# A change to a kernel

A Trainium2 kernel in raw Bass. Each change is traced through the code before it is run; then its result is given, and at the end why.

## The inputs

From the reference program:

~~~python
D_MODEL = 2048
BATCH = 1
SEQ = 256
DEPTH = 1
CHUNK = 64
N_MEM = 256
MIX_WIDTH = D_MODEL
W_A = MIX_WIDTH // 2
G_A = 8
GA_DIM = W_A // G_A
SGU_BLOCK = 128
W_B = MIX_WIDTH - W_A
H_B = 8
DH_B = W_B // H_B
Q_BLOCK = 128
X_HEADS = 4
X_DH = D_MODEL // X_HEADS
D_FF = 5632
EPS = 1e-6
kernel_name = "hybrid_sgu_stickbreak_macaron_block"
_drawn_inputs = setup_inputs
def setup_inputs(seed: int = 0) -> dict:
    key = jax.random.key(seed)
    ks = jax.random.split(key, 32)
    f32 = jnp.float32
    def w(k, shape, fan_in):
        return jax.random.normal(k, shape, f32) * (fan_in ** -0.5)
    def gain(k, shape):
        return 1.0 + 0.05 * jax.random.normal(k, shape, f32)
    L = DEPTH
    return {
        "x": jax.random.normal(ks[0], (BATCH, SEQ, D_MODEL), f32),
        "mem": jax.random.normal(ks[1], (BATCH, N_MEM, D_MODEL), f32),
        "ffn1_norm": gain(ks[2], (L, D_MODEL)),
        "ffn1_w_in": w(ks[3], (L, D_MODEL, 2 * D_FF), D_MODEL),
        "ffn1_w_out": w(ks[4], (L, D_FF, D_MODEL), D_FF),
        "mix_norm": gain(ks[5], (L, D_MODEL)),
        "w_mix_in": w(ks[6], (L, D_MODEL, 2 * W_A + 3 * W_B), D_MODEL),
        "ln_v_gain": gain(ks[7], (L, W_A)),
        "ln_v_bias": 0.02 * jax.random.normal(ks[8], (L, W_A), f32),
        "spatial_w": w(ks[9], (L, G_A, SGU_BLOCK, SGU_BLOCK), SGU_BLOCK),
        "spatial_b": 1.0 + 0.1 * jax.random.normal(ks[10], (L, G_A, SGU_BLOCK), f32),
        "gnorm_a": gain(ks[11], (L, W_A)),
        "gnorm_b": gain(ks[12], (L, W_B)),
        "w_mix_out": w(ks[13], (L, MIX_WIDTH, D_MODEL), MIX_WIDTH),
        "cross_norm": gain(ks[14], (L, D_MODEL)),
        "mem_norm": gain(ks[15], (L, D_MODEL)),
        "w_cq": w(ks[16], (L, D_MODEL, D_MODEL), D_MODEL),
        "w_ckv": w(ks[17], (L, D_MODEL, 2 * D_MODEL), D_MODEL),
        "w_co": w(ks[18], (L, D_MODEL, D_MODEL), D_MODEL),
        "ffn2_norm": gain(ks[19], (L, D_MODEL)),
        "ffn2_w_in": w(ks[20], (L, D_MODEL, 2 * D_FF), D_MODEL),
        "ffn2_w_out": w(ks[21], (L, D_FF, D_MODEL), D_FF),
        "final_norm": gain(ks[22], (D_MODEL,)),
    }
def setup_inputs(seed=0):
    import zlib
    import numpy as np
    out = dict(_drawn_inputs(seed))
    spreads = {}
    factors = {'ln_v_gain': 3.582,
     'ln_v_bias': 8.0,
     'cross_norm': 8.0,
     'mem_norm': 8.0,
     'ffn2_norm': 4.025}
    for name, (base, spread) in spreads.items():
        noise = np.random.default_rng([zlib.crc32(name.encode()), seed]).standard_normal(out[name].shape)
        drawn = base * np.exp(spread * noise) if base else spread * noise
        out[name] = __import__('jax').numpy.asarray(drawn.astype(out[name].dtype))
    for name, factor in factors.items():
        out[name] = (out[name] * factor).astype(out[name].dtype)
    return out
~~~

## The kernel

This version passes the check below. Parts that the changes do not touch are left out, as marked.

~~~python
from contextlib import ExitStack
import concourse.bass as bass
from concourse import mybir
from concourse.alu_op_type import AluOpType as ALU
P = 128
D = 2048
TOK = 256
FF = 5632
W_GROUP = 1024
HEADS_B = 8
EPS = 1e-6
CH = 512
NT = TOK // P
UK = 2
RING = 4
DC = D // CH
KT = D // P
U8 = KT // UK
FKT = FF // P
U22 = FKT // UK
WARM = 8
FJ = FF // CH
OUT_SCALE = float(D) ** -0.5
PAIR = 2 * U8
FAST = 3
def pair_order():
    plain = [(0, u) for u in range(FAST, U8)] + [(1, u) for u in range(FAST, U8)]
    order = []
    for s in range(FAST):
        order += [("fast", s), ("fast", s)] + plain[:2]
        plain = plain[2:]
    return order + plain
PAIR_ORDER = pair_order()
FAST_AT = [PAIR_ORDER.index(("fast", s)) for s in range(FAST)]
# ... lines 35 to 43 stand in the diff
CKV = MIX_IN + 10 * U8
MIX_OUT = CKV + 2 * DC * U8
CQ = MIX_OUT + DC * U8
CO = CQ + DC * U8
FFN2_IN = CO + DC * U8
FFN2_OUT = FFN2_IN + 2 * FJ * U8
# ... lines 50 to 52 left out
FILLS = [("x", U8), ("hid1", FJ), ("h1", DC), ("ya0", 1), ("ya1", 1), ("yb0", 1), ("yb1", 1),
         ("h2", DC)] + [(f"cq{k}", 1) for k in range(DC)] + [("h3", DC), ("hid2", FJ)]
PE_FILLS = [("h2", 1)]
TURNS = [("hid1", FJ), ("h1", DC), ("qk", 4), ("ya0", 1), ("ya1", 1), ("ck0", 1), ("yb0", 1),
# ... lines 57 to 61 left out
AUX += ["s0", "pt0", "o0", "s1", "pt1", "o1", "s2", "pt2", "o2", "s3", "pt3", "o3"]
# ... lines 63 to 75 left out
def number(order, name, k=0):
    n = 0
    for other, count in order:
        if other == name:
            return n + k
        n += count
    raise KeyError(name)
def split_number(name, k=0):
    return number(FILLS, name, k)
# ... lines 85 to 111 left out
def encoder_block(nc, x, x_cols, mem, mem_cols, first_cols, ws_cols, ffn1_w_in, ffn1_w_out, w_mix_in,
# ... lines 113 to 119 left out
    with ctx:
        def sb(name, shape, dt=f32, scope=ctx):
            return scope.enter_context(nc.sbuf_tensor(name, shape, dt))
        def sem(name):
            return ctx.enter_context(nc.semaphore(name))
# ... lines 125 to 138 left out
        first_exp = sb("first_exp", [P, 1])
        sb("gap", [P, 14])
        with ExitStack() as early:
# ... lines 142 to 144 left out
            mix_hi = [sb(f"mix_hi{s}", [P, 3, P], f32r, early) for s in range(FAST)]
# ... lines 146 to 148 left out
        a_hi = sb("a_hi", [P, KT, TOK], f32r)
        a_lo = sb("a_lo", [P, KT, TOK], f32r)
        b_hi = sb("b_hi", [P, KT, TOK], f32r)
        b_lo = sb("b_lo", [P, KT, TOK], f32r)
        raw = sb("raw", [P, RING, UK, CH])
        w_hi = sb("w_hi", [P, RING, UK, CH], f32r)
# ... lines 155 to 159 left out
        ones = sb("ones", [P, P])
# ... lines 161 to 206 left out
        def k_hi(head):
            return a_hi[:, 4 * head:4 * head + 4]
        def v_hi(head):
            return a_lo[:, 4 * head:4 * head + 4].rearrange("p (m b) n -> p m (b n)", m=NT)
        final_gain = row_gain[:].rearrange("p a n -> p (a n)").rearrange("p (a n) -> p a n", a=1)
        acc = ctx.enter_context(nc.psum_tensor("acc", [P, 2 * NT, CH], f32))
        tp = ctx.enter_context(nc.psum_tensor("tp", [P, 4, TOK], f32))
        aux = ctx.enter_context(nc.psum_tensor("aux", [P, 2, CH], f32))
# ... lines 215 to 217 left out
        sum_p6, sum_p7 = aux[:, 0], aux[:, 1]
        stage4 = stage[:].rearrange("p t (a n) -> p (t a) n", a=2)
# ... lines 220 to 223 left out
        w_used = sem("w_used")
# ... lines 225 to 227 left out
        turned = sem("turned")
        t_hi = sem("t_hi")
        t_read = sem("t_read")
# ... lines 231 to 296 left out
        out_stored = sem("out_stored")
        mix_ready = sem("mix_ready")
        mix_hi_done = sem("mix_hi_done")
        mix_lo_done = sem("mix_lo_done")
        t1_done = sem("t1_done")
        t2_done = sem("t2_done")
# ... lines 303 to 309 stand in the diff
        gate_added = sem("gate_added")
        gate_read = sem("gate_read")
        up_read = sem("up_read")
        h_back = sem("h_back")
        act_self = sem("act_self")
        dve_self = sem("dve_self")
# ... lines 316 to 319 left out
        silus = {FFN1_IN: 0, FFN2_IN: FJ}
        fast_pairs = {FFN1_IN: 0, FFN2_IN: FJ - 1}
        def fast_count(base, j, s):
            return FAST * fast_pairs[base] - FAST + s + FAST * j
        def fast_done(base):
            return base + PAIR * (FJ - 1) + FAST_END
        def loads_of(base, j, p):
            return 16 * (slot_loads(base, p % RING) + p // RING + rate(p, PAIR) * j) + 16
        @block.sync
        def _(eng):
# ... lines 330 to 339 left out
            def send(turn, src, ready, count):
                eng.wait_ge(ready, count)
                eng.dma_start(bounce[bass.ds(turn, 1)].rearrange("a (t p) n -> p (a t) n", p=P), src
                              ).then_inc(sent, 16)
            def fetch(turn, first=False):
                eng.wait_ge(sent, 16 * turn + 16)
                if not first:
                    eng.wait_ge(turned, turn)
                for q in range(4):
                    eng.dma_start(xs[32 * q:32 * q + 32],
                                  bounce[bass.ds(turn, 1), :, q * P:(q + 1) * P].rearrange(
                                      "a (b j) n -> j (a b) n", j=32)).then_inc(fetched, 16)
            def chunk(w, index, base, after_long=False, late=None, early=None, first=False, last=None,
                      before=None):
                for u in range(U8):
                    for turn, at in ((late, 0), (early, 2)):
                        if turn and u == at:
                            send(*turn)
                        if turn and u == at + 2:
                            fetch(*turn[:1], first)
# ... lines 360 to 367 left out
            def load_x_t(u):
                eng.dma_start(x_t[:, UK * u:UK * u + UK], x_cols[:, UK * u:UK * u + UK]
# ... lines 370 to 374 left out
            def ffn_in(w, base, hid, late=None, last=None):
                if base == FFN1_IN:
# ... lines 377 to 388 left out
                with eng.Fori(1, FJ) as j:
                    for p in range(PAIR):
                        if p == SEND_AT:
                            send(number(TURNS, hid) - 1 + j, stage[:], hid_done, silus[base] + j)
                        if p == FETCH_AT:
                            fetch(number(TURNS, hid) - 1 + j, first=base == FFN1_IN)
                        load(w, PAIR * j + p, base + PAIR * j, p)
            def h_again(in_base, q):
                if in_base == FFN1_IN:
                    load_x(q)
                    return
                turn = number(TURNS, "h3", q)
                eng.dma_start(h[:, :, q * CH:(q + 1) * CH],
                              bounce[turn:turn + 1].rearrange("a (t p) n -> p (a t) n", p=P)).then_inc(h_back, 16)
            def ffn_out(w, base, hid, in_base, name):
                for u in range(U22):
                    if u == RING:
                        eng.wait_ge(w_used, fast_done(in_base))
                    if RING <= u < RING + DC:
                        h_again(in_base, u - RING)
                    if u == U8:
                        send(number(TURNS, hid, FJ - 1), stage[:], hid_done, silus[in_base] + FJ)
                    if u == U8 + 2:
                        fetch(number(TURNS, hid, FJ - 1))
# ... lines 413 to 472 left out
        def _(eng):
# ... lines 474 to 478 left out
            eng.memset(ones[:], 1.0).then_inc(ones_set, 1)
# ... lines 480 to 512 left out
            eng.wait_ge(w_used, fast_done(FFN1_IN))
# ... lines 514 to 518 left out
            eng.wait_ge(w_used, MIX_IN)
            eng.wait_ge(turned, number(TURNS, "h1", DC - 1) + 1)
# ... lines 521 to 534 left out
            for j in range(4):
                eng.wait_ge(exp_done, j + 1)
                for lo in (0, 2 * P):
                    blk = ex[:, :, lo:lo + P]
# ... lines 539 to 545 left out
            eng.wait_ge(w_used, fast_done(FFN2_IN))
# ... lines 547 to 555 left out
        def _(eng):
# ... lines 557 to 561 left out
            def split(base, n, u, length=U8, after_long=False, wait=True):
                loads = slot_loads(base, u % RING) + u // RING + rate(u, length) * n
                eng.wait_ge(w_loaded[u % RING], 16 * loads + 16)
                if wait:
                    eng.wait_ge(w_used, base + length * n + (u - ring_distance(u, after_long) + 1))
                eng.activation(w_hi[:, u % RING], raw[:, u % RING], ACT.Copy).then_inc(w_hi_done, 1)
            def fill_hi(ready, count, dst, gain=None, src=tp[:]):
                eng.wait_ge(ready, count)
                if gain is None:
                    eng.activation(dst, src, ACT.Copy).then_inc(t_hi, 1)
                    return
                for i in range(4):
                    last = eng.activation(dst[:, i], tp[:, i], ACT.Copy,
                                          scale=gains[:, bass.ds(gain + i, 1)])
                last.then_inc(t_hi, 1)
            def x_hi(u):
                eng.wait_ge(x_t_in[u], 16)
                for k in range(UK * u, UK * u + UK):
                    last = eng.activation(a_hi[:, k], x_t[:, k], ACT.Copy,
# ... lines 581 to 583 left out
            def mem_part_hi(q):
                eng.wait_ge(mem_t_in[q], 16)
                for k in range(4 * q, 4 * q + 4):
                    last = eng.activation(b_hi[:, k], mem_t[:, k], ACT.Copy,
# ... lines 588 to 590 left out
            def squares(name, n, src):
                if name != "x" or n > 0:
                    eng.wait_ge(sq_done, number(SQUARES, name) + n)
                for t in range(NT):
# ... lines 595 to 597 left out
                    eng.activation(junk[:], src[:, t], ACT.Square, scale=OUT_SCALE if name == "out" else 1.0,
# ... lines 599 to 603 left out
            def to_stage(first, acc_at, rs, free, count):
                eng.wait_ge(w_used, first + U8)
                eng.wait_ge(free, count)
                for t in range(NT):
                    last = eng.activation(stage[:, t], acc[:, NT * acc_at + t], ACT.Copy,
                                          scale=rstd[:, stat(rs), t:t + 1])
                last.then_inc(staged, 1)
            def mix_parts_hi(base, s, hi, used):
                eng.wait_ge(mix_ready, FAST * (fast_pairs[base] > 0) + s + 1)
                eng.activation(mix_hi[s][:], stage4[:, 2:4].rearrange("p a (b n) -> p (a b) n", b=2)[:, 0:3],
                               ACT.Copy)
                eng.wait_ge(w_used, base + used)
                eng.activation(hi[:, UK * s, P:TOK], stage4[:, 3, P:TOK], ACT.Copy).then_inc(mix_hi_done, 1)
            def ffn_in(base, rs, first, hid, first_hi):
                def silu(gate_used):
                    eng.wait_ge(stat_out, stat(rs) + 1)
                    eng.wait_ge(w_used, gate_used)
                    eng.wait_ge(mix_lo_done, FAST * (fast_pairs[base] > 0) + FAST)
                    for t in range(NT):
                        last = eng.activation(stage[:, t], acc[:, t], ACT.Silu,
                                              scale=rstd[:, stat(rs), t:t + 1])
                    last.then_inc(silu_done, 1)
                def fast_hi(j, s):
                    p = FAST_AT[s]
                    eng.wait_ge(t1_done, fast_count(base, j, s) + 1)
                    split(base, j, p, PAIR)
# ... lines 630 to 648 stand in the diff
                    for t in range(NT):
                        last = eng.activation(stage[:, t], stage[:, t], ACT.Silu,
                                              scale=rstd[:, stat(rs), t:t + 1])
                    last.then_inc(silu_done, 1)
                    split(base, j, PAIR - 1, PAIR)
                first(silu)
# ... lines 655 to 658 left out
            def ffn_out(base, hid, name, h_hi, gain):
                for u in range(U22):
                    split(base, 0, u, U22)
                    if u == U8 + 1:
                        fill_hi(turned, number(TURNS, hid, FJ - 1) + 1, hid_hi[:, FKT - KT - 4:FKT - KT])
                with eng.Fori(1, DC) as n:
                    for u in range(U22):
# ... lines 666 to 669 left out
                        if u == U8 + 1 and h_hi is not None:
                            fill_hi(turned, number(TURNS, name) + n,
# ... lines 672 to 676 left out
            eng.activation(nmax[:, 0:1], ones[:, 0:1], ACT.Copy).then_inc(act_self, 1)
            steps[0] += 1
            def first_pair_of_x(silu):
                for p in range(2 * U8):
                    if p == 0:
# ... lines 682 to 685 left out
                        eng.activation(a_hi[:, 1], x_t[:, 1], ACT.Copy,
# ... lines 687 to 695 left out
                        eng.wait_ge(w_loaded[p], 16)
                        eng.activation(w_hi[:, p, 1], raw[:, p, 1], ACT.Copy).then_inc(w_hi_done, 1)
                        continue
                    split(FFN1_IN, p // U8, p % U8, wait=p >= RING)
                    if 10 <= p < 10 + DC:
# ... lines 701 to 708 stand in the diff
            eng.wait_ge(other_gains_in, 16)
            ffn_out(FFN1_OUT, "hid1", "h1", a_hi, GAIN_AT["mix_norm"])
            def gelu(c, done):
                eng.wait_ge(w_used, done)
                for t in range(NT):
                    last = eng.activation(uv[:, t, MIX_COLS[c]:MIX_COLS[c] + CH], acc[:, NT * (c % 2) + t],
                                          ACT.Gelu_apprx_tanh, scale=rstd[:, stat("h1"), t:t + 1])
                last.then_inc(gelu_done, 1)
            for c in range(10):
                first = MIX_IN + U8 * c
                for u in range(U8):
# ... lines 720 to 750 left out
                    if u == 2 and c == 1:
                        fill_hi(turned, number(TURNS, "h1", 3) + 1, a_hi[:, 3 * 4:4 * 4],
                                GAIN_AT["mix_norm"] + 3 * 4)
            for c in range(2 * DC):
                first = CKV + U8 * c
                for u in range(U8):
                    split(CKV, c, u)
                    if u == 2 and c == 0:
                        eng.activation(first_exp[:], ones[:, 0:1], ACT.Exp)
                    if u == 0 and c == 0:
                        eng.activation(tri_r[:], tri[:], ACT.Copy).then_inc(sums_ready, 1)
                        eng.activation(ones_r[:], ones[:], ACT.Copy).then_inc(sums_ready, 1)
# ... lines 763 to 765 left out
                    if (c, u) in Y_AT:
                        q = Y_AT.index((c, u))
                        fill_hi(turned, number(TURNS, Y_FILLS[q]) + 1, a_hi[:, 4 * q:4 * q + 4], Y_GAINS[q])
# ... lines 769 to 775 left out
                    if u == 5 and c < 4:
# ... lines 777 to 779 left out
                        eng.activation(sp[:], sp[:], ACT.Ln, bias=ones[:, 0:1]).then_inc(log_done, 1)
# ... lines 781 to 786 left out
            def turned_h2_hi(n):
                fill_hi(turned, number(TURNS, "h2", n) + 1, b_hi[:, 4 * n:4 * n + 4],
# ... lines 789 to 804 left out
            def keys_hi(head):
                eng.wait_ge(w_used, CQ)
                eng.wait_ge(turned, number(TURNS, f"ck{head}") + 1)
                eng.activation(k_hi(head), mem_k[:, 4 * head:4 * head + 4], ACT.Copy).then_inc(k_hi_done, 1)
            def values_hi(head):
                eng.wait_ge(w_used, CQ)
# ... lines 811 to 813 left out
            def queries_hi(head):
                if head:
                    eng.wait_ge(aux_full, AUX.index(f"s{head - 1}") + 1)
                fill_hi(turned, number(TURNS, f"cq{head}") + 1, q_hi[:])
# ... lines 818 to 820 left out
            def head_out_hi(head):
                eng.wait_ge(aux_full, AUX.index(f"o{head}") + 1)
                eng.activation(a_hi[:, 4 * head:4 * head + 4], aux4, ACT.Copy).then_inc(o_hi, 1)
            for c in range(DC):
                for u in range(U8):
# ... lines 826 to 847 left out
                    if u == 6 and c == 0:
                        fill_hi(t_full, number(PE_FILLS, "h2") + 1, b_hi[:, 3 * 4:4 * 4],
                                GAIN_AT["cross_norm"] + 3 * 4)
            def turned_h3_hi(k):
                fill_hi(turned, number(TURNS, "h3", k) + 1, b_hi[:, 4 * k:4 * k + 4],
# ... lines 853 to 882 left out
            def first_pair_of_h3(silu):
                for p in range(2 * U8):
                    split(FFN2_IN, p // U8, p % U8)
                    if (DC, p) in H3_AT:
                        turned_h3_hi(H3_AT.index((DC, p)))
                    if p == 4:
# ... lines 889 to 896 stand in the diff
            ffn_out(FFN2_OUT, "hid2", "out", None, None)
            def last_square(t, count, cols):
                eng.wait_ge(last_done, count)
                if t:
                    eng.wait_ge(last_sq, 1)
                eng.activation(junk[:, cols], h[:, t, slice(D - CH + cols.start, D - CH + cols.stop)],
# ... lines 903 to 906 left out
            for n in range(DC):
                if n == DC - 1:
                    eng.wait_ge(last_scaled, 1)
                src = stage[:, 0] if n == DC - 1 else h[:, 0, n * CH:(n + 1) * CH]
                eng.activation(h[:, 0, n * CH:(n + 1) * CH], src, ACT.Copy,
# ... lines 912 to 918 left out
        def _(eng):
# ... lines 920 to 928 left out
            def fill_lo(split_fill, dst, hi, gain=None, src=tp[:]):
                eng.wait_ge(t_hi, split_fill + 1)
                if gain is None:
                    eng.tensor_tensor(dst, src, hi.bitcast(f32), ALU.subtract).then_inc(t_read, 1)
                    return
                for i in range(4):
                    last = eng.scalar_tensor_tensor(
                        out=dst[:, i], in0=tp[:, i], scalar=gains[:, bass.ds(gain + i, 1)],
                        in1=hi[:, i].bitcast(f32), op0=ALU.mult, op1=ALU.subtract)
                last.then_inc(t_read, 1)
            def x_lo(u):
                eng.wait_ge(t_hi, split_number("x", u) + 1)
                for k in range(UK * u, UK * u + UK):
                    g = GAIN_AT["ffn1_norm"] + k
                    last = eng.scalar_tensor_tensor(
                        out=a_lo[:, k], in0=x_t[:, k], scalar=gains[:, g:g + 1],
                        in1=a_hi[:, k].bitcast(f32), op0=ALU.mult, op1=ALU.subtract)
                last.then_inc(t_read, 1)
            def mem_part_lo(q):
                eng.wait_ge(mem_hi, q + 1)
                for k in range(4 * q, 4 * q + 4):
                    g = GAIN_AT["mem_norm"] + k
                    last = eng.scalar_tensor_tensor(
                        out=b_lo[:, k], in0=mem_t[:, k], scalar=gains[:, g:g + 1],
                        in1=b_hi[:, k].bitcast(f32), op0=ALU.mult, op1=ALU.subtract)
                last.then_inc(mem_lo, 1)
            def turn(k, dst):
                eng.wait_ge(fetched, 64 * k + 64)
                eng.transpose(dst.rearrange("p k (b j) -> p b k j", j=32),
                              xs.rearrange("p b (k i) -> p b k i", i=32)).then_inc(turned, 1)
            def turn_fill(name, n, k):
                eng.wait_ge(t_read, number(FILLS, name) + n)
                turn(k, tp[:])
            def residual(done, acc_at, n, scale=1.0):
                eng.wait_ge(w_used, done)
                cols = h[:, :, bass.ds(CH * n, CH)]
                eng.scalar_tensor_tensor(out=cols, in0=acc[:, bass.ds(NT * acc_at, NT), :], scalar=scale,
# ... lines 966 to 973 left out
            def values(done, acc_at, rs, dst):
                eng.wait_ge(w_used, done)
                for t in range(NT):
                    last = eng.tensor_scalar(dst[:, t], acc[:, NT * acc_at + t],
                                             rstd[:, stat(rs), t:t + 1], None, ALU.mult)
                last.then_inc(val_done, 1)
            def mix_parts(s, hi, lo):
                whole = stage4[:, 0:2].rearrange("p a (b n) -> p (a b) n", b=2)
                parts = stage4[:, 2:4].rearrange("p a (b n) -> p (a b) n", b=2)
                chain(eng.tensor_tensor(stage4[:, 0:2], hi[:, UK * s:UK * s + UK].bitcast(f32),
                                        lo[:, UK * s:UK * s + UK].bitcast(f32), ALU.add))
                chain(eng.tensor_tensor(parts[:, 0:2], whole[:, 1:2].broadcast_to([P, 2, P]), whole[:, 0::3],
                                        ALU.subtract))
                chain(eng.tensor_tensor(parts[:, 2], parts[:, 1], whole[:, 0], ALU.subtract))
                eng.tensor_tensor(parts[:, 3], parts[:, 2], whole[:, 2], ALU.add).then_inc(mix_ready, 1)
            def mix_parts_lo(base, s, hi, lo):
                eng.wait_ge(mix_hi_done, FAST * (fast_pairs[base] > 0) + s + 1)
                parts = stage4[:, 2:4].rearrange("p a (b n) -> p (a b) n", b=2)
                eng.tensor_tensor(mix_lo[s][:], parts[:, 0:3], mix_hi[s][:].bitcast(f32), ALU.subtract)
                eng.tensor_tensor(lo[:, UK * s, P:TOK], parts[:, 3], hi[:, UK * s, P:TOK].bitcast(f32),
                                  ALU.subtract).then_inc(mix_lo_done, 1)
            def ffn_in(base, rs, first, hid, first_hi, first_lo):
                def up_drained(j):
                    eng.wait_ge(gate_read, silus[base] + 1 + j)
                    eng.wait_ge(w_used, base + PAIR + PAIR * j)
                    eng.tensor_tensor(shared[:], acc[:, NT:2 * NT], shared[:], ALU.subtract).then_inc(up_read, 1)
# ... lines 1000 to 1007 left out
                def weight_sums(j, s):
                    p = FAST_AT[s]
                    r = p % RING
                    count = fast_count(base, j, s) + 1
# ... lines 1012 to 1014 left out
                    if s:
                        eng.wait_ge(t_lo_done, count - 1)
# ... lines 1017 to 1022 left out
                def unit_lo(j, p):
                    split(p, base + PAIR * j + p)
                def fast_lo(j, s):
                    weight_sums(j, s)
                    unit_lo(j, FAST_AT[s])
                    unit_lo(j, FAST_AT[s] + 1)
                    eng.wait_ge(t_hi_done, fast_count(base, j, s) + 1)
                    eng.tensor_tensor(t_lo_part[:], t_raw[:], t_hi_part[:].bitcast(f32), ALU.subtract
                                      ).then_inc(t_lo_done, 1)
                def pair(j, hi, lo):
# ... lines 1033 to 1056 stand in the diff
                    unit_lo(j, PAIR - 2)
                    eng.wait_ge(gate_added, done)
                    p5 = sum_p5.rearrange("p (a n) -> p a n", a=1).broadcast_to([P, NT, CH])
                    eng.tensor_tensor(shared[:], shared[:], p5, ALU.subtract).then_inc(gate_read, 1)
# ... lines 1061 to 1068 stand in the diff
                    pair(j, hid_hi[:, bass.ds(4 * j - 4 - KT, 4), :],
                         hid_lo[:, bass.ds(4 * j - 4 - KT, 4), :])
                return up_drained, hidden
            def ffn_out(base, hidden, hid, name, hi, lo, gain):
                for u in range(U22):
                    split(u, base + u)
# ... lines 1075 to 1078 left out
                    if u == U8:
                        turn_fill(hid, FJ - 1, number(TURNS, hid, FJ - 1))
                    if u == U8 + 1:
                        fill_lo(split_number(hid, FJ - 1), hid_lo[:, FKT - KT - 4:FKT - KT],
# ... lines 1083 to 1089 left out
                with eng.Fori(1, DC) as n:
                    for u in range(U22):
                        split(u, base + U22 * n + u)
                        if u == 3:
                            eng.wait_ge(w_used, base + U22 * n)
                            if hi is not None:
                                eng.wait_ge(sent, 16 * number(TURNS, hid, FJ - 1) + 16 * n)
                            else:
                                eng.wait_ge(sent, 16 * number(TURNS, hid, FJ - 1) + 16)
                            eng.scalar_tensor_tensor(
                                out=stage[:], in0=acc[:, bass.ds(NT * ((n - 1) % 2), NT), :], scalar=0.5,
                                in1=h[:, :, bass.ds(CH * n - CH, CH)], op0=ALU.mult, op1=ALU.add
                                ).then_inc(res_done, 1)
                        if u == 5:
                            eng.wait_ge(res_done, number(RESIDUAL, name) + n)
                            cols = h[:, :, bass.ds(CH * n - CH, CH)]
                            if hi is not None:
                                eng.tensor_scalar(cols, stage[:], 1.0, None, ALU.mult)
                            for t in range(NT if hi is None else 0):
                                eng.tensor_tensor(cols[:, t:t + 1], stage[:, t:t + 1],
                                                  final_gain[:, :, bass.ds(CH * n - CH, CH)], ALU.mult)
                        if u == U8 and hi is not None:
                            turn_fill(name, n - 1, number(TURNS, name) - 1 + n)
                        if u == U8 + 1 and hi is not None:
                            fill_lo(split_number(name) - 1 + n, lo[:, bass.ds(4 * n - 4, 4), :],
                                    hi[:, bass.ds(4 * n - 4, 4), :], gain - 4 + 4 * n)
            eng.wait_ge(gains_in, 16)
            eng.sem_inc(res_done, 1)
            def first_pair_of_x():
                for p in range(2 * U8):
                    if p == 0:
                        eng.tensor_scalar(a_hi[:, 0], first_x, gains[:, FIRST_GAIN:FIRST_GAIN + 1], None, ALU.mult
                                          ).then_inc(first_x_hi, 1)
                        for k, src, ready in ((0, first_x, first_x_hi), (1, x_t[:, 1], t_hi)):
                            eng.wait_ge(ready, 1)
                            eng.scalar_tensor_tensor(
                                out=a_lo[:, k], in0=src, scalar=gains[:, FIRST_GAIN + k:FIRST_GAIN + k + 1],
                                in1=a_hi[:, k].bitcast(f32), op0=ALU.mult, op1=ALU.subtract
                                ).then_inc((first_lo, t_read)[k], 1)
# ... lines 1129 to 1136 left out
                        eng.tensor_tensor(w_lo[:, p, 0], raw[:, p, 0], w_hi[:, p, 0].bitcast(f32),
                                          ALU.subtract).then_inc(first_lo, 1)
                        eng.wait_ge(w_hi_done, p + 1)
                        eng.tensor_tensor(w_lo[:, p, 1], raw[:, p, 1], w_hi[:, p, 1].bitcast(f32),
                                          ALU.subtract).then_inc(w_lo_done, 1)
                        continue
# ... lines 1143 to 1153 stand in the diff
            ffn_out(FFN1_OUT, hidden, "hid1", "h1", a_hi, a_lo, GAIN_AT["mix_norm"])
            def normalise_v(half):
                v = uv[:, :, W_GROUP + half * CH:W_GROUP + (half + 1) * CH]
                k = stat(f"ln{half}")
                eng.wait_ge(gelu_done, half + 1)
                for t in range(NT):
# ... lines 1160 to 1190 left out
            for c in range(10):
                first = MIX_IN + U8 * c
                for u in range(U8):
# ... lines 1194 to 1230 left out
                    if u == 2 and c == 1:
                        fill_lo(split_number("h1", 3), a_lo[:, 12:16], a_hi[:, 12:16],
# ... lines 1233 to 1236 left out
                    if u == 0 and 6 <= c <= 9:
                        at = (0, HEADS_B, 4, HEADS_B + 4)[c - 6]
                        turn(number(TURNS, "qk", c - 6), qk_t[:, at:at + 4])
# ... lines 1240 to 1250 left out
            for c in range(2 * DC):
                first = CKV + U8 * c
                for u in range(U8):
# ... lines 1254 to 1283 left out
                    if u == 3 and 1 <= c <= 4:
                        eng.wait_ge(aux_full, AUX.index(f"av{c - 1}") + 1)
                        mixed = aux[:, 0].rearrange("p (a t d) -> p a t d", a=2, t=NT)
# ... lines 1287 to 1352 left out
            def head_out_lo(head):
                eng.wait_ge(o_hi, head + 1)
                g = 4 * head
                eng.tensor_tensor(a_lo[:, g:g + 4], aux4, a_hi[:, g:g + 4].bitcast(f32), ALU.subtract
                                  ).then_inc(aux_read, 1)
            def turn_q(head):
                turn_fill(f"cq{head}", 0, number(TURNS, f"cq{head}"))
                fill_lo(split_number(f"cq{head}"), q_lo[:], q_hi[:])
            for c in range(DC):
                first = CQ + U8 * c
                for u in range(U8):
# ... lines 1364 to 1384 left out
                    if u == 6 and c == 0:
                        mean_square("h2", DC, D)
                        fill_lo(split_number("h2", 3), b_lo[:, 12:16], b_hi[:, 12:16],
                                GAIN_AT["cross_norm"] + 12)
            def turned_h3(c, u):
# ... lines 1390 to 1392 left out
                if (c, u) in H3_AT:
                    k = H3_AT.index((c, u))
                    fill_lo(split_number("h3", k), b_lo[:, 4 * k:4 * k + 4],
                            b_hi[:, 4 * k:4 * k + 4], GAIN_AT["ffn2_norm"] + 4 * k)
# ... lines 1397 to 1422 left out
            def first_pair_of_h3():
                for p in range(2 * U8):
                    split(p % U8, FFN2_IN + p)
                    if p < U8:
                        turned_h3(DC, p)
                    if p == 3:
                        residual(FFN2_IN, 1, DC - 1)
                    if p == 6:
                        mean_square("h3", DC, D)
                    if p == 9:
                        turn_fill("h3", DC - 1, number(TURNS, "h3", DC - 1))
# ... lines 1434 to 1444 stand in the diff
            def last_residual(t, cols):
                c = h[:, t, slice(D - CH + cols.start, D - CH + cols.stop)]
                eng.scalar_tensor_tensor(out=c, in0=acc[:, NT + t, cols], scalar=0.5, in1=c, op0=ALU.mult,
                                         op1=ALU.add).then_inc(last_done, 1)
            def last_mean(t, parts):
                eng.wait_ge(sq_done, number(SQUARES, "out", DC - 2) + 1)
# ... lines 1451 to 1482 left out
        def _(eng):
            def products(unit, slot, k_of, acc_at, start, stop):
                eng.wait_ge(w_lo_done, unit + 1)
                for i in range(UK):
                    x_hi, x_lo = k_of(i)
                    for t in range(NT):
                        dst = acc[:, bass.ds(NT * acc_at + t, 1), :]
# ... lines 1490 to 1493 left out
                        last = eng.matmul(dst, x_lo[:, rows], w_hi[:, slot, i], start=False,
                                          stop=stop and i == UK - 1)
                last.then_inc(w_used, 1)
            def unit_d(first, u, hi, lo, acc_at):
                products(first + u, u % RING,
                         lambda i: (hi[:, UK * u + i], lo[:, UK * u + i]), acc_at, u == 0, u == U8 - 1)
# ... lines 1500 to 1504 left out
            def ffn_in(base, hi, lo, first):
                def three(dst, x, w, start, stop):
                    eng.matmul(dst, x[0], w[0], start=start, stop=False)
                    eng.matmul(dst, x[0], w[1], start=False, stop=False)
                    return eng.matmul(dst, x[1], w[0], start=False, stop=stop)
                def block_of(k, t):
                    rows = slice(t * P, (t + 1) * P)
                    return hi[:, k, rows], lo[:, k, rows]
                def ring_block(p, i):
                    return w_hi[:, p % RING, i], w_lo[:, p % RING, i]
                def sum_block(i):
                    return t_hi_part[:, i], t_lo_part[:, i]
                def fast(j, s):
                    p = FAST_AT[s]
                    unit = base + PAIR * j + p
                    start, stop = s == 0, s == FAST - 1
                    s3, s1, s2 = [(mix_hi[s][:, i], mix_lo[s][:, i]) for i in range(3)]
# ... lines 1522 to 1536 stand in the diff
                    for i in range(UK):
                        for t in range(NT):
                            start = p == UP_START and i == 0 and t == 1
                            stop = u == U8 - 1 and i == UK - 1
                            last = three(acc[:, NT * side + t], block_of(UK * u + i, t), ring_block(p, i), start, stop)
                    last.then_inc(w_used, 1)
                first()
                eng.wait_ge(silu_done, silus[base] + 1)
                eng.wait_ge(mix_lo_done, FAST * (fast_pairs[base] > 0) + FAST)
                with eng.Fori(1, FJ) as j:
                    eng.wait_ge(gate_read, silus[base] + j)
                    for p in range(PAIR):
                        if p in FAST_AT:
                            fast(j, FAST_AT.index(p))
                        elif PAIR_ORDER[p][0] != "fast":
                            plain(j, p)
            def ffn_out(base, in_base, hi, lo, hid, name):
                def k_tile(k):
                    return (hi[:, k], lo[:, k]) if k < KT else (hid_hi[:, k - KT], hid_lo[:, k - KT])
                def unit(n, u, acc_at):
                    products(base + U22 * n + u, u % RING, lambda i: k_tile(UK * u + i), acc_at,
                             u == 0, u == U22 - 1)
                eng.wait_ge(gate_read, silus[in_base] + FJ)
                eng.wait_ge(t_read, number(FILLS, hid, FJ - 2) + 1)
                for u in range(U22):
                    if u == U22 - 2:
                        eng.wait_ge(t_read, number(FILLS, hid, FJ - 1) + 1)
# ... lines 1564 to 1574 left out
                for t in range(NT):
                    rows = slice(t * P, (t + 1) * P)
                    dst = acc[:, NT * (n % 2) + t]
                    def last_products(tiles, cols, to, start=False, stop=False):
                        for k in tiles:
                            u, i = k // UK, k % UK
# ... lines 1581 to 1590 left out
                    if t < NT - 1:
                        last_products(range(FKT - RING * UK, FKT), slice(0, CH), dst, stop=True
# ... lines 1593 to 1595 left out
                    last_products(range(FKT - RING * UK, FKT - LAST_HALVED), slice(0, CH), dst)
# ... lines 1597 to 1601 left out
            def fill_h(name, res, n):
                eng.wait_ge(res_done, number(RESIDUAL, res, n) + 1)
                eng.wait_ge(t_read, number(FILLS, name, n))
                fill(lambda k, t: h[:, t, CH * n + k * P:CH * n + (k + 1) * P])
            eng.wait_ge(ones_set, 1)
            for _ in range(WARM):
                eng.matmul(aux[:, 0, 0:P], ones[:], ones[:], start=True, stop=True)
            eng.wait_ge(consts, 2)
            def by_part(p, tiles, x_hi_in, w_hi_in, x_lo_in, w_lo_in):
                side, u = FIRST_PAIR[p]
                def part(x, w, start=False):
                    for k in tiles:
                        for t in range(NT):
                            last = eng.matmul(acc[:, NT * side + t], x[:, k, t * P:(t + 1) * P],
                                              w[:, p % RING, k - UK * u], start=start and k == 0, stop=False)
# ... lines 1617 to 1619 left out
                part(a_hi, w_hi, start=True)
                eng.wait_ge(*x_lo_in)
                part(a_lo, w_hi)
                eng.wait_ge(*w_lo_in)
                return part(a_hi, w_lo)
            def first_pair_of_x():
                by_part(0, [0], (first_x_hi, 1), (first_hi, 1), (first_lo, 1), (first_lo, 2))
                by_part(0, [1], (t_hi, 1), (w_hi_done, 1), (t_read, 1), (w_lo_done, 1)).then_inc(w_used, 1)
                for p in range(1, 2 * U8):
                    side, u = FIRST_PAIR[p]
                    if p < HALVED:
                        x_hi_in, x_lo_in = (t_hi, u + 1), (t_read, u + 1)
                        by_part(p, [UK * u], x_hi_in, (first_hi, 1 + p), x_lo_in, (first_lo, 2 + p))
                        by_part(p, [UK * u + 1], x_hi_in, (w_hi_done, p + 1), x_lo_in, (w_lo_done, p + 1)
                                ).then_inc(w_used, 1)
                        continue
                    if p < 6:
                        by_part(p, [UK * u, UK * u + 1], (t_hi, u + 1), (w_hi_done, p + 1), (t_read, u + 1),
                                (w_lo_done, p + 1)).then_inc(w_used, 1)
                        continue
                    eng.wait_ge(t_read, number(FILLS, "x", u) + 1)
                    products(FFN1_IN + p, p % RING,
                             lambda i: (a_hi[:, UK * u + i], a_lo[:, UK * u + i]), side, False, u == U8 - 1)
            ffn_in(FFN1_IN, a_hi, a_lo, first_pair_of_x)
            ffn_out(FFN1_OUT, FFN1_IN, b_hi, b_lo, "hid1", "h1")
            def head_pair(base, hi, lo, name):
                for pos, (c, u) in enumerate(HEAD_PAIR):
                    if u == 0:
                        eng.wait_ge(res_done, number(RESIDUAL, name, 2 + c) + 1)
                    if u % 2 == 0 and c == 0:
                        eng.wait_ge(t_read, number(FILLS, name, u // 2) + 1)
# ... lines 1651 to 1676 left out
            for c in range(2 * DC):
# ... lines 1678 to 1682 left out
                for u in range(U8):
# ... lines 1684 to 1686 left out
                    if u == 1 and c < 4:
                        if c % 2 == 0:
                            eng.wait_ge(turned, number(TURNS, "qk", 3) + 1)
# ... lines 1690 to 1710 left out
                    if u == 7 and c < 4:
# ... lines 1712 to 1714 left out
                        mixed = aux[:, 0].rearrange("p (a t d) -> p a t d", a=2, t=NT)
# ... lines 1716 to 1724 left out
            for c in range(DC):
# ... lines 1726 to 1730 left out
                for u in range(U8):
                    if c == 0 and u % 2 == 0:
                        eng.wait_ge(t_read, number(FILLS, Y_FILLS[u // 2]) + 1)
                    unit_d(first, u, a_hi, a_lo, c % 2)
            def scores(head):
                eng.wait_ge(t_hi, split_number(f"cq{head}") + 1)
                eng.wait_ge(k_lo_done, head + 1)
                eng.wait_ge(aux_read, AUX.index(f"s{head}"))
                for t in range(NT):
# ... lines 1740 to 1743 left out
                    if t == 0:
                        eng.wait_ge(t_read, number(FILLS, f"cq{head}") + 1)
# ... lines 1746 to 1771 left out
            for c in range(DC):
# ... lines 1773 to 1777 left out
                for u in range(U8):
                    if c == 0 and u % 2 == 0:
                        eng.wait_ge(t_read, number(FILLS, "h2", u // 2) + 1)
# ... lines 1781 to 1811 left out
def lay_out(inputs):
    import numpy as np
    turned = np.arange(CH).reshape(4, 4, 32).transpose(1, 0, 2).reshape(-1)
# ... lines 1815 to 1883 left out
~~~

## The check

Each version is built for the chip and then run in the instruction-level simulator with its race detector on. The run must end, and the outputs must be finite and agree with the reference within bounds. A version can fail by a data race, a semaphore race, a deadlock, NaN or inf, wrong values, a read of memory that it has not written, or a refusal by the build. The simulator fills memory that was never written with NaN and refuses most reads of bytes that still belong to an earlier tile.

## Change 1, to the kernel above

~~~diff
--- before.py
+++ after.py
@@ -35,9 +35,10 @@
 FAST_END = FAST_AT[-1] + 2
 GATE_END = PAIR_ORDER.index((0, U8 - 1)) + 1
 UP_START = PAIR_ORDER.index((1, FAST))
-SEND_AT = 7
-MIX_AT = [10, 12, 14][-FAST:]
-FETCH_AT = 10
+SEND_AT = 12
+FETCH_AT = 14
+X_MIX_AT = [5, 7, 9]
+H3_MIX_AT = [9, 11, 13]
 FFN1_IN = 0
 FFN1_OUT = FFN1_IN + 2 * FJ * U8
 MIX_IN = FFN1_OUT + DC * U22
@@ -303,7 +304,6 @@
         t_summed = sem("t_summed")
         t_hi_done = sem("t_hi_done")
         t_lo_done = sem("t_lo_done")
-        t_used = sem("t_used")
         p1_copied = sem("p1_copied")
         p6_added = sem("p6_added")
         p7_added = sem("p7_added")
@@ -630,19 +630,18 @@
                     split(base, j, p + 1, PAIR)
                     eng.wait_ge(t_summed, fast_count(base, j, s) + 1)
                     if s:
-                        eng.wait_ge(t_used, fast_count(base, j, s))
+                        eng.wait_ge(w_used, base + PAIR * j + FAST_AT[s - 1] + 2)
                     eng.activation(t_hi_part[:], t_raw[:], ACT.Copy).then_inc(t_hi_done, 1)
                 def pair(j, hid_dst):
                     for s in range(FAST):
                         fast_hi(j, s)
                         split(base, j, FAST_AT[s] + 2, PAIR)
-                        if s == FAST - 1:
-                            fill_hi(turned, number(TURNS, hid) + j, hid_dst, src=stage4)
                         split(base, j, FAST_AT[s] + 3, PAIR)
                     for p in range(4 * FAST, PAIR - 3):
                         split(base, j, p, PAIR)
                     eng.wait_ge(w_used, base + PAIR * j + FAST_END)
                     eng.activation(copy_p1, sum_p1, ACT.Copy).then_inc(p1_copied, 1)
+                    fill_hi(turned, number(TURNS, hid) + j, hid_dst, src=stage4)
                     split(base, j, PAIR - 3, PAIR)
                     split(base, j, PAIR - 2, PAIR)
                     eng.wait_ge(gate_added, fast_pairs[base] + j)
@@ -701,8 +700,10 @@
                         q = p - 10
                         eng.wait_ge(x_in[q], 16)
                         squares("x", q, h[:, :, q * CH:(q + 1) * CH])
-                    if p - 1 in MIX_AT:
-                        s = MIX_AT.index(p - 1)
+                    if p == 14:
+                        eng.activation(first_exp[:], ones[:, 0:1], ACT.Silu)
+                    if p - 1 in X_MIX_AT:
+                        s = X_MIX_AT.index(p - 1)
                         mix_parts_hi(FFN1_IN, s, a_hi, FIRST_PAIR.index((1, s)) + 1)
                 silu(FFN1_IN + FIRST_PAIR.index((0, U8 - 1)) + 1)
             ffn_in(FFN1_IN, "x", first_pair_of_x, "hid1", b_hi)
@@ -889,8 +890,10 @@
                         residual_squares("h3", DC - 1)
                     if p == 10:
                         turned_h3_hi(DC - 1)
-                    if p - 1 in MIX_AT:
-                        s = MIX_AT.index(p - 1)
+                    if p == 6:
+                        eng.activation(first_exp[:], ones[:, 0:1], ACT.Silu)
+                    if p - 1 in H3_MIX_AT:
+                        s = H3_MIX_AT.index(p - 1)
                         mix_parts_hi(FFN2_IN, s, b_hi, HEAD_PAIR.index((1, s)) + 1)
                 silu(FFN2_IN + HEAD_END)
             ffn_in(FFN2_IN, "h3", first_pair_of_h3, "hid2", a_hi)
@@ -1033,24 +1036,23 @@
                     done = fast_pairs[base] + j
                     for s in range(FAST):
                         fast_lo(j, s)
-                        if s == FAST - 1:
-                            turn(number(TURNS, hid) - 1 + j, stage4)
                         unit_lo(j, FAST_AT[s] + 2)
                         if s == 0:
                             up_drained(j - 1)
-                        if s == FAST - 1:
-                            fill_lo(split_number(hid) - 1 + j, lo, hi, src=stage4)
                         unit_lo(j, FAST_AT[s] + 3)
-                        if s == 0:
+                        if s == 1:
                             hidden(j - 1)
                     for p in range(4 * FAST, PAIR - 3):
                         unit_lo(j, p)
+                    turn(number(TURNS, hid) - 1 + j, stage4)
                     eng.wait_ge(p1_copied, done)
                     eng.tensor_tensor(shared[:, 0], sum_p6, copy_p1, ALU.add).then_inc(p6_added, 1)
+                    fill_lo(split_number(hid) - 1 + j, lo, hi, src=stage4)
                     unit_lo(j, PAIR - 3)
                     eng.wait_ge(p6_added, done)
                     eng.tensor_tensor(shared[:, 1], shared[:, 0], sum_p7, ALU.subtract).then_inc(p7_added, 1)
                     eng.wait_ge(w_used, base + PAIR * j + GATE_END)
+                    eng.wait_ge(t_read, number(FILLS, hid) + j)
                     eng.tensor_tensor(stage[:, 0], acc[:, 0], copy_p1, ALU.add)
                     eng.wait_ge(p7_added, done)
                     eng.tensor_tensor(stage[:, 1], acc[:, 1], shared[:, 1], ALU.add).then_inc(gate_added, 1)
@@ -1061,8 +1063,6 @@
                     unit_lo(j, PAIR - 1)
                 first()
                 eng.sem_inc(gate_read, 1)
-                mixed = (a_hi, a_lo) if base == FFN1_IN else (b_hi, b_lo)
-                mix_parts_lo(base, MIX_AT.index(PAIR - 2), *mixed)
                 with eng.Fori(1, DC + 1) as j:
                     pair(j, first_hi[:, bass.ds(4 * j - 4, 4), :], first_lo[:, bass.ds(4 * j - 4, 4), :])
                 with eng.Fori(DC + 1, FJ) as j:
@@ -1143,11 +1143,11 @@
                     split(p, p)
                     if p == 10 + DC:
                         mean_square("x", DC, D)
-                    if p - 2 in MIX_AT:
-                        mix_parts_lo(FFN1_IN, MIX_AT.index(p - 2), a_hi, a_lo)
-                    if p in MIX_AT:
-                        mix_parts(MIX_AT.index(p), a_hi, a_lo)
-                    if p == 8:
+                    if p - 2 in X_MIX_AT:
+                        mix_parts_lo(FFN1_IN, X_MIX_AT.index(p - 2), a_hi, a_lo)
+                    if p in X_MIX_AT:
+                        mix_parts(X_MIX_AT.index(p), a_hi, a_lo)
+                    if p == 4:
                         chain(eng.memset(shared[:], 0.0))
             hidden = ffn_in(FFN1_IN, "x", first_pair_of_x, "hid1", b_hi, b_lo)
             eng.wait_ge(other_gains_in, 16)
@@ -1434,11 +1434,11 @@
                     if p == 10:
                         fill_lo(split_number("h3", 3), b_lo[:, 12:16], b_hi[:, 12:16],
                                 GAIN_AT["ffn2_norm"] + 12)
-                    if p - 2 in MIX_AT:
-                        mix_parts_lo(FFN2_IN, MIX_AT.index(p - 2), b_hi, b_lo)
-                    if p in MIX_AT:
-                        mix_parts(MIX_AT.index(p), b_hi, b_lo)
-                    if p == 8:
+                    if p - 2 in H3_MIX_AT:
+                        mix_parts_lo(FFN2_IN, H3_MIX_AT.index(p - 2), b_hi, b_lo)
+                    if p in H3_MIX_AT:
+                        mix_parts(H3_MIX_AT.index(p), b_hi, b_lo)
+                    if p == 4:
                         chain(eng.memset(shared[:], 0.0))
             hidden = ffn_in(FFN2_IN, "h3", first_pair_of_h3, "hid2", a_hi, a_lo)
             ffn_out(FFN2_OUT, hidden, "hid2", "out", None, None, None)
@@ -1522,15 +1522,15 @@
                     eng.wait_ge(w_lo_done, unit + 1)
                     three(sum_p1, block_of(UK * s, 0), ring_block(p, 1), start, stop)
                     three(sum_p5, s1, ring_block(p, 0), start, stop).then_inc(w_used, 1)
-                    eng.wait_ge(t_lo_done, fast_count(base, j, s) + 1)
-                    three(sum_p7, s3, sum_block(0), start, stop)
-                    three(sum_p6, s2, sum_block(1), start, stop)
-                    three(acc[:, 1], block_of(UK * s + 1, 1), sum_block(2), start, False).then_inc(t_used, 1)
                     eng.wait_ge(w_lo_done, unit + 2)
                     three(acc[:, 0], block_of(UK * s + 1, 0), ring_block(p + 1, 0), start, False)
                     if s == 0:
                         eng.wait_ge(up_read, silus[base] + j)
-                    three(acc[:, NT], block_of(UK * s, 1), ring_block(p + 1, 1), start, False).then_inc(w_used, 1)
+                    three(acc[:, NT], block_of(UK * s, 1), ring_block(p + 1, 1), start, False)
+                    eng.wait_ge(t_lo_done, fast_count(base, j, s) + 1)
+                    three(sum_p7, s3, sum_block(0), start, stop)
+                    three(sum_p6, s2, sum_block(1), start, stop)
+                    three(acc[:, 1], block_of(UK * s + 1, 1), sum_block(2), start, False).then_inc(w_used, 1)
                 def plain(j, p):
                     side, u = PAIR_ORDER[p]
                     eng.wait_ge(w_lo_done, base + PAIR * j + p + 1)
~~~

### Trace

1. Hunks in order.
- Constants: `SEND_AT` 7→12, `FETCH_AT` 10→14, `MIX_AT` split into `X_MIX_AT` and `H3_MIX_AT`.
- Semaphore `t_used` removed.
- ACT `fast_hi`: the guard on `t_hi_part` becomes a `w_used` wait.
- ACT `pair`: `fill_hi` from `stage4` moves behind `copy_p1`.
- ACT first pairs: dummy Silu into `first_exp`, new mix positions.
- DVE `pair`: `turn` and `fill_lo` move behind unit 12, `hidden` moves to s=1, new `t_read` wait before writing `stage[:, 0]`.
- DVE `ffn_in`: trailing `mix_parts_lo` removed.
- DVE first pairs: new mix positions, `shared` memset at p=4.
- PE `fast`: the three sum products go last; the second `w_used` increment covers them.

2. Constants. `PAIR`=16. The order is fast at 0,1; (0,3),(0,4) at 2,3; fast 4,5; (0,5),(0,6) at 6,7; fast 8,9; (0,7) at 10; (1,3)..(1,7) at 11..15. So `FAST_AT`=[0,4,8], `FAST_END`=10, `GATE_END`=11, `UP_START`=11. The middle loop `range(12, 13)` holds p=12 only.

3. Is `t_hi_part` still protected? At s=1 ACT waits `w_used` >= base+16j+0+2, the increment on the last matmul of fast 0, which reads `sum_block(2)`. At s=2 the count is base+16j+6. TensorE matmuls complete in program order, so the earlier sum products are covered too. At s=0 there is no wait, but `split(base, j, 1, PAIR)` reuses the slot of the previous trip's unit 13, beyond unit 9. `t_lo_part` is written after `t_hi_done`, hence after the same wait. Protected.

4. Can the delayed second `w_used` stall anything? Fast 0 needs `t_lo_done`, produced in `fast_lo(j, 0)` after units 0 and 1 and `t_hi_done`. ACT produces that after splits 0 and 1, which wait only on units of the previous trip. The `up_read` wait needs `up_drained(j-1)`, placed after DVE unit 2; unit 2 needs ACT split 2, which waits for the previous unit 14. Nothing there needs the current unit 1. Splits 4 and 5 need units 0 and 1 released; `t_lo_done` for s=0 precedes them on DVE. No cycle. The counts for j=1: PE waits `up_read` silus+1, and `up_drained(0)` supplies it.

5. PSUM starts after the reordering. `acc[:, 0]`, `acc[:, 1]` and `acc[:, NT]` each get their start matmul at s=0, before plain unit 2. `acc[:, NT]` stays behind `up_read`. `acc[:, 3]` starts at p=11. The gate banks are guarded by `gate_read` at the top of the trip. `copy_p1` waits `w_used` 10, which now includes `sum_p6` and `sum_p7` products; DVE reads those after `p1_copied`. No engine reads a bank still being written by those products.

6. Send, fetch and turn. SP issues loads 8..11, then `send` before load 12. It waits `hid_done` silus+j, from `hidden(j-1)` after DVE unit 7. Units up to 7 need no load beyond 7. Loads 12 and 13 need slots of units 8 and 9; then comes the fetch, then load 14. DVE needs `fetched` only after unit 12. ACT also reaches unit 12 without load 14. No cycle at j=1, at j=5 (where the destination changes) or at j=10.

7. Does the `turn` overwrite `stage` while the send reads it? `fetch` waits `sent` 16*turn+16, and `turn` waits `fetched` 64k+64, so the send has landed. For FFN1 `first` is true and the wait on `turned` is skipped; is `xs` then overwritten under the previous transpose? The fetch follows `sent`, which follows `hid_done`, from a DVE instruction after the previous turn on a strict FIFO engine. That orders it.

8. `stage` afterwards. ACT `fill_hi` waits `turned` number+j; turn k=number-1+j supplies that count. `fill_lo` waits `t_hi` split+1, so both the turn's write and the ACT read are finished. The new `t_read` wait is number(FILLS)+j: for hid1 with 8 x fills, j=1 gives 9, the count after this `fill_lo`; j=10 gives 18. Only then is `stage[:, 0]` written. ACT: `copy_p1`, then `fill_hi`; DVE: `turn`, then `p1_copied`, then `fill_lo`. Each wait points backwards.

9. `hidden` later: it reads `shared` and the silu'd `stage`. The next write of `shared[:, 0]` stands after the turn, which waits through `hid_done`, `sent` and `fetched`. Closed by that chain. The body of `hidden` is left out.

10. First pairs, X. `mix_parts` at 5,7,9; ACT halves at 6,8,10; DVE lo halves at 7,9,11. At p=7 `mix_parts_lo(0)` comes before `mix_parts(1)`, so `stage` is free. ACT at p=6 waits `w_used` of `FIRST_PAIR.index((1, 0))+1`; unit 6's lo part precedes the DVE's next wait, so an index up to 6 works, then 8 and 10 for the others. `FIRST_PAIR` is left out; parts with `p < 6` wait on `t_hi` u+1, which suits interleaving but does not prove it. `memset` at 4 is chained before the first mix, and its self-wait covers earlier `x_lo` writes on DVE.

11. First pair, H3: mix at 9,11,13, ACT at 10,12,14, DVE lo at 11,13,15. The last lands inside range(16), so the removed trailing call is accounted for, and X ends at 11. `silu` and PE both wait `mix_lo_done` for all three. `HEAD_PAIR` is left out; its indices must be at most 10, 12 and 14.

12. Do the early mix writes hit live bytes? `mix_hi` sits in the `early` scope, whose space is handed out again. `h_again` waits `fast_done` before refilling `h`, which shows that `h` shares bytes with some fast-path buffers. ACT reads `h` in `squares("x", q)` at p=10..13, now after `mix_hi[0]` at p=6. If `mix_hi` lay on `h`, values would be lost. Before the change `mix_hi[0]` was written at p=11 and `mix_lo[0]` at 12, with squares of q=2 and 3 still to come, so an overlap would have to miss those columns. The allocation lines are left out, so this stays open; the three T buffers (6 KiB each), written only in the loop, would cover the 16 KiB of `h` if they come first.

13. Dummy Silu: input `ones` was read by ACT already, output `first_exp` is a [P, 1] SBUF tensor with no printed reader. The table switch costs time only. `t_used` has no printed user left.

14. Weighing. The loop reordering closes everywhere. The riskiest new access is the late `turn` into `stage4` followed by the gate write, closed by `eng.wait_ge(t_read, number(FILLS, hid) + j)`. What remains is the overlay of `mix_hi`/`mix_lo` in step 12, possibly a race or wrong values, and the unseen pair orders. A pass is the forecast.

Verdict before the run: it passes the check (chance of passing: 72 in 100).

### Result

The version passed the check. It also gave the right result on a Trainium2 chip.

## Why change 1 passed

A near version failed with a data race:

~~~text
PsumBankConflict: PSUM bank conflict (core 0): DVE READ(aux) and the earlier PE WRITE(aux) both use PSUM bank 6, partitions 0-31, and nothing orders them: the earlier instruction is PE instruction #308 and engine DVE is only synchronized with PE instructions through #302.
Prior Instruction I-7137 :  PE Matmult out=[dt.float32@aux_set:[[1024, 128], [1, 512]]] in=[dt.float32r@t_hi_part_set+512:[[1536, 128], [1, 512]], dt.float32r@mix_lo2_set+256:[[384, 128], [1, 128]]] start_tensor_calc=False stop_tensor_calc=True tile_size=(128, 128) tile_position=(0, 0) 
[cut]
~~~

From that version to this one:

~~~diff
--- before.py
+++ after.py
@@ -305,5 +305,4 @@
         t_hi_done = sem("t_hi_done")
         t_lo_done = sem("t_lo_done")
-        t_used = sem("t_used")
         p1_copied = sem("p1_copied")
         p6_added = sem("p6_added")
@@ -632,5 +631,5 @@
                     eng.wait_ge(t_summed, fast_count(base, j, s) + 1)
                     if s:
-                        eng.wait_ge(t_used, fast_count(base, j, s))
+                        eng.wait_ge(w_used, base + PAIR * j + FAST_AT[s - 1] + 2)
                     eng.activation(t_hi_part[:], t_raw[:], ACT.Copy).then_inc(t_hi_done, 1)
                 def pair(j, hid_dst):
@@ -1528,9 +1527,9 @@
                     if s == 0:
                         eng.wait_ge(up_read, silus[base] + j)
-                    three(acc[:, NT], block_of(UK * s, 1), ring_block(p + 1, 1), start, False).then_inc(w_used, 1)
+                    three(acc[:, NT], block_of(UK * s, 1), ring_block(p + 1, 1), start, False)
                     eng.wait_ge(t_lo_done, fast_count(base, j, s) + 1)
                     three(sum_p7, s3, sum_block(0), start, stop)
                     three(sum_p6, s2, sum_block(1), start, stop)
-                    three(acc[:, 1], block_of(UK * s + 1, 1), sum_block(2), start, False).then_inc(t_used, 1)
+                    three(acc[:, 1], block_of(UK * s + 1, 1), sum_block(2), start, False).then_inc(w_used, 1)
                 def plain(j, p):
                     side, u = PAIR_ORDER[p]
~~~

The weak place is `sum_p6`, which is `aux[:, 0]`. TensorE writes it and VectorE reads it in `eng.tensor_tensor(shared[:, 0], sum_p6, copy_p1, ALU.add)`. The only order runs through ACT: `eng.wait_ge(w_used, base + PAIR * j + FAST_END)`, the copy, then `p1_copied`. `FAST_END` is 10, so that wait is met by the second `w_used` increment of the fast pair at 8.

In this version that increment sits on `three(acc[:, 1], ..., sum_block(2), start, False)`, after both sum products. The PSUM and TensorE pages say matmuls complete in program order, so the count covers them.

The near version incremented on the `acc[:, NT]` product instead. The message fits exactly: `t_hi_part_set+512` is `sum_block(1)`, `mix_lo2_set+256` is `s2` for s=2, and the stop flag marks the last of three matmuls. Three for `sum_p7` and three for `sum_p6` lead from #302 to #308. The DVE read is likely the `p6_added` instruction; the message does not print it. The deciding rule is the page's: engines must be ordered per PSUM bank and quadrant.

In the kernel before the change the sum products stood ahead of the second `w_used` increment, which protected the same read. The increment's new place also lets the `FAST_AT[s - 1] + 2` wait replace `t_used` for `t_hi_part`.

The trace in hindsight. Step 5 decided it: it counted `w_used` 10 as covering the `sum_p6` and `sum_p7` products before VectorE reads them. Step 3 closed the replaced `t_used` guard with counts 2 and 6. Step 14 named the late `turn` as riskiest, while the near run points at the bank that step 5 had closed. Steps 7 and 9 rest on the left-out body of `hidden`, step 10 on `FIRST_PAIR` and `chain`, step 11 on `HEAD_PAIR`, and step 12 guesses at the allocation. The passing check found no fault from the earlier mix positions or the overlay in the simulator, and the chip's result was right too; the left-out layout itself stays unseen.

To carry over. When matmuls are reordered around a semaphore increment, recount which PSUM writes each existing wait on it still covers; the increment must sit on or after the last write that another engine reads behind that count.
